# Splitting the post-mixer residual add between the Vector engine and GpSimd

A Trainium2 kernel in raw Bass, reviewed for correctness before it was run.

## The reference

~~~python
import jax, jax.numpy as jnp
from jax import lax
import numpy as np
D_MODEL = 1024
BATCH = 1
SEQ = 1024
DEPTH = 1
CHUNK = 64
Q_BLOCK = 128
N_MIXERS = 3
SB_HEADS = 16
SB_HEAD_DIM = D_MODEL // SB_HEADS
CONV_WIDTH = 3
ML_HEADS = 8
ML_QK_DIM = D_MODEL // (2 * ML_HEADS)
ML_V_DIM = D_MODEL // ML_HEADS
ML_QK_WIDTH = ML_HEADS * ML_QK_DIM
ML_IN_WIDTH = 2 * ML_QK_WIDTH + 2 * D_MODEL + 2 * ML_HEADS
D_FF = ((8 * D_MODEL + 3 * 256 - 1) // (3 * 256)) * 256
N_SB = (DEPTH + 2) // N_MIXERS
N_GC = (DEPTH + 1) // N_MIXERS
N_ML = DEPTH // N_MIXERS
RMS_EPS = 1e-6
kernel_name = "hybrid_stickbreak_conv_mlstm_encoder"
def rmsnorm(x, g):
    xf = x.astype(jnp.float32)
    y = xf * lax.rsqrt(jnp.mean(xf * xf, axis=-1, keepdims=True) + RMS_EPS)
    return (y * g.astype(jnp.float32)).astype(x.dtype)
def stick_breaking_mixer(h, w_qkv, w_o):
    bsz, seq, _ = h.shape
    q, k, v = jnp.split(h @ w_qkv, 3, axis=-1)
    def heads(t):
        return t.reshape(bsz, seq, SB_HEADS, SB_HEAD_DIM).transpose(0, 2, 1, 3)
    q, k, v = heads(q), heads(k), heads(v)
    scale = SB_HEAD_DIM ** -0.5
    outs = []
    for blk in range(seq // Q_BLOCK):
        t0, t1 = blk * Q_BLOCK, (blk + 1) * Q_BLOCK
        z = jnp.einsum('bhqd,bhkd->bhqk', q[:, :, t0:t1], k[:, :, :t1]).astype(jnp.float32) * scale
        before = jnp.arange(t1)[None, :] < jnp.arange(t0, t1)[:, None]
        log_stay = jnp.where(before, jax.nn.log_sigmoid(-z), 0.0)
        log_pass = lax.cumsum(log_stay, axis=3, reverse=True) - log_stay
        a = jnp.where(before, jnp.exp(jax.nn.log_sigmoid(z) + log_pass), 0.0)
        outs.append(jnp.einsum('bhqk,bhkd->bhqd', a.astype(v.dtype), v[:, :, :t1]))
    o = jnp.concatenate(outs, axis=2).transpose(0, 2, 1, 3).reshape(bsz, seq, D_MODEL)
    return o @ w_o
def gated_conv_mixer(h, w_in, conv_w, conv_b, w_out):
    b_gate, c_gate, u = jnp.split(h @ w_in, 3, axis=-1)
    cu = c_gate * u
    y = lax.conv_general_dilated(
        cu, conv_w[:, None, :].astype(cu.dtype), window_strides=(1,),
        padding=[(CONV_WIDTH - 1, 0)], dimension_numbers=('NWC', 'WIO', 'NWC'),
        feature_group_count=D_MODEL) + conv_b
    return (b_gate * y) @ w_out
def _mlstm_chunk_step(carry, inp):
    c_state, n_state, m_state = carry
    qc, kc, vc, igc, lfc = inp
    L = qc.shape[2]
    b = jnp.cumsum(lfc, axis=-1)
    causal = jnp.tril(jnp.ones((L, L), dtype=bool))
    log_d = jnp.where(causal, b[..., :, None] - b[..., None, :] + igc[..., None, :], -jnp.inf)
    m_inter = b + m_state[..., None]
    m_t = jnp.maximum(m_inter, jnp.max(log_d, axis=-1))
    d_mat = jnp.exp(log_d - m_t[..., None])
    inter = jnp.exp(m_inter - m_t)
    s = jnp.einsum('bhtd,bhsd->bhts', qc, kc) * d_mat
    num = jnp.einsum('bhts,bhsv->bhtv', s, vc) + inter[..., None] * jnp.einsum('bhvd,bhtd->bhtv', c_state, qc)
    den = jnp.sum(s, axis=-1) + inter * jnp.einsum('bhd,bhtd->bht', n_state, qc)
    h_out = num / jnp.maximum(jnp.abs(den), jnp.exp(-m_t))[..., None]
    b_last = b[..., -1]
    log_w = b_last[..., None] - b + igc
    m_new = jnp.maximum(b_last + m_state, jnp.max(log_w, axis=-1))
    w = jnp.exp(log_w - m_new[..., None])
    decay = jnp.exp(b_last + m_state - m_new)
    c_new = decay[..., None, None] * c_state + jnp.einsum('bhs,bhsv,bhsd->bhvd', w, vc, kc)
    n_new = decay[..., None] * n_state + jnp.einsum('bhs,bhsd->bhd', w, kc)
    return (c_new, n_new, m_new), h_out
def mlstm_mixer(h, w_in, b_i, b_f, w_out):
    bsz, seq, _ = h.shape
    cuts = [ML_QK_WIDTH, 2 * ML_QK_WIDTH, 2 * ML_QK_WIDTH + D_MODEL,
            2 * ML_QK_WIDTH + 2 * D_MODEL, 2 * ML_QK_WIDTH + 2 * D_MODEL + ML_HEADS]
    q, k, v, o_pre, i_pre, f_pre = jnp.split(h @ w_in, cuts, axis=-1)
    def heads(t, dh):
        return t.reshape(bsz, seq, ML_HEADS, dh).transpose(0, 2, 1, 3).astype(jnp.float32)
    q = heads(q, ML_QK_DIM)
    k = heads(k, ML_QK_DIM) * (ML_QK_DIM ** -0.5)
    v = heads(v, ML_V_DIM)
    ig = (i_pre + b_i).astype(jnp.float32).transpose(0, 2, 1)
    lf = jax.nn.log_sigmoid((f_pre + b_f).astype(jnp.float32)).transpose(0, 2, 1)
    n_chunks = seq // CHUNK
    def chunks(t):
        return jnp.moveaxis(t.reshape(bsz, ML_HEADS, n_chunks, CHUNK, *t.shape[3:]), 2, 0)
    init = (jnp.zeros((bsz, ML_HEADS, ML_V_DIM, ML_QK_DIM), jnp.float32),
            jnp.zeros((bsz, ML_HEADS, ML_QK_DIM), jnp.float32),
            jnp.zeros((bsz, ML_HEADS), jnp.float32))
    _, hs = lax.scan(_mlstm_chunk_step, init, (chunks(q), chunks(k), chunks(v), chunks(ig), chunks(lf)))
    hs = jnp.moveaxis(hs, 0, 2).reshape(bsz, ML_HEADS, seq, ML_V_DIM)
    hs = hs.transpose(0, 2, 1, 3).reshape(bsz, seq, D_MODEL).astype(h.dtype)
    return (jax.nn.sigmoid(o_pre) * hs) @ w_out
def swiglu_ffn(h, w_gu, w_down):
    g, u = jnp.split(h @ w_gu, 2, axis=-1)
    return (jax.nn.silu(g) * u) @ w_down
def setup_inputs(seed: int = 0) -> dict:
    key = jax.random.key(seed)
    ks = jax.random.split(key, 20)
    f32 = jnp.float32
    def dense(k, shape):
        return jax.random.normal(k, shape, f32) * (shape[-2] ** -0.5)
    def gain(k):
        return 1.0 + 0.05 * jax.random.normal(k, (DEPTH, D_MODEL), f32)
    return {
        "x": jax.random.normal(ks[0], (BATCH, SEQ, D_MODEL), f32),
        "ln_mix_pre": gain(ks[1]),
        "ln_mix_post": gain(ks[2]),
        "ln_ffn_pre": gain(ks[3]),
        "ln_ffn_post": gain(ks[4]),
        "sb_w_qkv": dense(ks[5], (N_SB, D_MODEL, 3 * D_MODEL)),
        "sb_w_o": dense(ks[6], (N_SB, D_MODEL, D_MODEL)),
        "gc_w_in": dense(ks[7], (N_GC, D_MODEL, 3 * D_MODEL)),
        "gc_conv_w": jax.random.normal(ks[8], (N_GC, CONV_WIDTH, D_MODEL), f32) * (CONV_WIDTH ** -0.5),
        "gc_conv_b": 0.02 * jax.random.normal(ks[9], (N_GC, D_MODEL), f32),
        "gc_w_out": dense(ks[10], (N_GC, D_MODEL, D_MODEL)),
        "ml_w_in": dense(ks[11], (N_ML, D_MODEL, ML_IN_WIDTH)),
        "ml_b_i": 0.1 * jax.random.normal(ks[12], (N_ML, ML_HEADS), f32),
        "ml_b_f": 3.0 + 0.5 * jax.random.normal(ks[13], (N_ML, ML_HEADS), f32),
        "ml_w_out": dense(ks[14], (N_ML, D_MODEL, D_MODEL)),
        "ffn_w_gu": dense(ks[15], (DEPTH, D_MODEL, 2 * D_FF)),
        "ffn_w_down": dense(ks[16], (DEPTH, D_FF, D_MODEL)),
    }
def reference(x, ln_mix_pre, ln_mix_post, ln_ffn_pre, ln_ffn_post,
              sb_w_qkv, sb_w_o, gc_w_in, gc_conv_w, gc_conv_b, gc_w_out,
              ml_w_in, ml_b_i, ml_b_f, ml_w_out, ffn_w_gu, ffn_w_down):
    for i in range(DEPTH):
        kind, j = i % N_MIXERS, i // N_MIXERS
        hn = rmsnorm(x, ln_mix_pre[i])
        if kind == 0:
            mixed = stick_breaking_mixer(hn, sb_w_qkv[j], sb_w_o[j])
        elif kind == 1:
            mixed = gated_conv_mixer(hn, gc_w_in[j], gc_conv_w[j], gc_conv_b[j], gc_w_out[j])
        else:
            mixed = mlstm_mixer(hn, ml_w_in[j], ml_b_i[j], ml_b_f[j], ml_w_out[j])
        x = x + rmsnorm(mixed, ln_mix_post[i])
        hn = rmsnorm(x, ln_ffn_pre[i])
        x = x + rmsnorm(swiglu_ffn(hn, ffn_w_gu[i], ffn_w_down[i]), ln_ffn_post[i])
    return x
_drawn_inputs = setup_inputs
def setup_inputs(seed=0):
    import zlib
    import numpy as np
    out = dict(_drawn_inputs(seed))
    spreads = {}
    factors = {}
    for name, (base, spread) in spreads.items():
        noise = np.random.default_rng([zlib.crc32(name.encode()), seed]).standard_normal(out[name].shape)
        drawn = base * np.exp(spread * noise) if base else spread * noise
        out[name] = __import__('jax').numpy.asarray(drawn.astype(out[name].dtype))
    for name, factor in factors.items():
        out[name] = (out[name] * factor).astype(out[name].dtype)
    return out
~~~

## The kernel before

This version passed the check below.

Parts that the change does not touch are left out, as marked.

~~~python
from contextlib import ExitStack
import concourse.bass as bass
from concourse import mybir
F32 = mybir.dt.float32
F32R = mybir.dt.float32r
ALU = mybir.AluOpType
ACT = mybir.ActivationFunctionType
P = 128
D = 1024
SEQ = 1024
KT = D // P
NT = SEQ // P
HALF = 512
HD = 64
PAIRS = D // (2 * HD)
D_FF = ((8 * D + 3 * 256 - 1) // (3 * 256)) * 256
NF = D_FF // P
NG = NF // 2
Z_SCALE = HD ** -0.5
EPS = 1e-6
UNITS1 = 4 * PAIRS
UNITS = UNITS1 + 3 * NF
SLOTS = 32
ROW_W = [SEQ - P * r for r in range(NT)]
ROW_AT = [sum(ROW_W[:r]) if r < 4 else sum(ROW_W[4:r]) for r in range(NT)]
A_SIZE = [sum(ROW_W[:4]), sum(ROW_W[4:])]
def row_chunks(r):
    return [(P * r, HALF), (HALF, SEQ)] if r < 4 else [(P * r, SEQ)]
CHUNKS = [(r, a, b, n == len(row_chunks(r)) - 1) for r in range(NT) for n, (a, b) in enumerate(row_chunks(r))]
NCH = len(CHUNKS)
LAST_CHUNK = [max(n for n, c in enumerate(CHUNKS) if c[0] == r) for r in range(NT)]
def z_slot(h, c):
    return 16 * h + (c if c < 8 else 8 + 2 * (c - 8))
Z_SLOT = {z_slot(h, c): (h, c) for h in range(2) for c in range(NCH)}
ROW_SLOT = {z_slot(h, LAST_CHUNK[r]) + 1: (h, r) for h in range(2) for r in range(NT)}
T_SLOT = {}
for _n, _s in enumerate((0, 1, 2, 3)):
    T_SLOT[_s] = [(_n, "prev", 1, 4 + _n)]
for _n, _s in enumerate((6, 8)):
    T_SLOT[_s] = [(4 + _n, "v", 0, 4 * _n)]
for _n in range(8):
    T_SLOT.setdefault(8 + _n, []).append((6 + _n, "lo", 0, _n))
    T_SLOT[24 + _n] = [(18 + _n, "lo", 1, _n)]
for _n, _s in enumerate((16, 18, 20, 22)):
    T_SLOT[_s] = [(14 + _n, "up", 0, 4 + _n)]
POOL_ROWS = [(0, r) for r in range(5, NT)]
AFTER_POOL_ROWS = (1, 0)
T_PER_STEP = 26
T_START = 2 * NT
AV_LAG = 2
def t_index(p, n):
    return T_START - 4 + T_PER_STEP * p + n
def av_index(p, kind, h, j):
    if kind == "prev":
        return 2 * NCH * p - 4 + (j - 4)
    return 2 * NCH * p + NCH * h + (j if kind == "lo" else 8 + j - 4)
ACC_OFF = {"v": 0, "wo": 2, "k": 18, "q": 20}
UNIT_OFF = {"v": 0, "wo": 1, "k": 2, "q": 3}
FILL_KIND = ["v", "wo", "k", "q"]
def acc_base(p):
    return 4 if isinstance(p, int) and p == 0 else 10 + 22 * (p - 1)
def unit_base(p):
    return 2 if isinstance(p, int) and p == 0 else 5 + 4 * (p - 1)
def step_units(p, kind):
    if isinstance(p, int) and p == 0:
        n = {"v": 0, "k": 1, "q": 2}[kind]
        return 4 + 2 * n, 2 + n
    if isinstance(p, int) and p == PAIRS:
        return acc_base(PAIRS - 1) + 18, unit_base(PAIRS - 1) + 2
    return acc_base(p) + ACC_OFF[kind], unit_base(p) + UNIT_OFF[kind]
def unit_parity(p, kind):
    return step_units(p, kind)[1] % 2 if isinstance(p, int) else (UNIT_OFF[kind] + 1) % 2
ACC_END = acc_base(PAIRS - 1) + 2 + 32
T_TRANS = T_START - 4 + T_PER_STEP * PAIRS + 4
T_END = T_TRANS + 2 * NT
def has_unit(p, s):
    if isinstance(p, int) and p == 0:
        return s // 8 != 1
    return s // 8 < 2 if isinstance(p, int) and p == PAIRS - 1 else True
O_SLOT = {2: [(-1, 1, 0, 0)], 3: [(-1, 1, 0, 1)], 6: [(-1, 1, 1, 0)], 7: [(-1, 1, 1, 1)],
          18: [(0, 0, 0, 0)], 19: [(0, 0, 0, 1)], 25: [(0, 0, 1, 0)], 26: [(0, 0, 1, 1)]}
TAIL_O_SLOT = {1: [(-1, 1, 0, 0), (-1, 1, 0, 1)], 5: [(-1, 1, 1, 0), (-1, 1, 1, 1)]}
TAIL, TAIL_SLOTS = 2, 6
def value_halves(s, first, tail):
    return [o for o in (TAIL_O_SLOT if tail else O_SLOT).get(s, []) if not (first and o[0] < 0)]
FIRST_ACC = [("k", 0), ("q", 0), ("k", 1), ("q", 1)]
FIRST_PARTS = {3: [(0, range(0, 2))], 4: [(0, range(2, KT))], 6: [(1, range(0, 5))],
               7: [(1, range(5, KT))],
               NT: [(2, range(KT)), (3, range(KT))]}
NORM = [(0, None, None, None),
        (1, 0, None, None),
        (2, 1, None, None),
        (3, 2, 0, None),
        (None, 3, 1, 0),
        (4, None, 2, 1),
        (5, 4, 3, 2),
        (6, 5, None, 3),
        (7, 6, 4, None),
        (None, 7, 5, 4),
        (None, None, 6, 5),
        (None, None, 7, 6),
        (None, None, None, 7)]
NORM_IN_TAIL = TAIL_SLOTS - TAIL
SQUARES = []
for _i, _row in enumerate(NORM):
    SQUARES += [("mix", _row[0])] * (_row[0] is not None)
    SQUARES += [("x2", NORM[_i - 1][1])] * (_i > 0 and NORM[_i - 1][1] is not None)
FIRST_SPLITS = {5: 1, 8: 2}
FIRST_CHUNKS = {7: 0, 8: 1, 9: 2}
def ring(m):
    return (0, 2, 1)[m % 3]
def square_index(kind, t):
    return NT + SQUARES.index((kind, t))
def encoder_layer(nc, x, g_mix_pre, g_mix_post, g_ffn_pre, g_ffn_post, units, out):
    ctx = ExitStack()
    with ctx:
        def sem(name):
            return ctx.enter_context(nc.semaphore(name))
        def alloc(stack, name, shape, dt=F32):
            return stack.enter_context(nc.sbuf_tensor(name, shape, dt))
        hnT_hi = alloc(ctx, "hnT_hi", [P, KT, SEQ], F32R)
        hnT_lo = alloc(ctx, "hnT_lo", [P, KT, SEQ], F32R)
        acc = alloc(ctx, "acc", [P, NT, D])
        raw = alloc(ctx, "raw", [P, 2, D])
        w_hi01 = alloc(ctx, "w_hi01", [P, 2, D], F32R)
        w_lo01 = alloc(ctx, "w_lo01", [P, 2, D], F32R)
        ident = alloc(ctx, "ident", [P, P])
        keep = alloc(ctx, "keep", [P, P], mybir.dt.bfloat16)
        ss = alloc(ctx, "ss", [P, 4 * NT])
        ms = alloc(ctx, "ms", [P, 3 * NT])
        rstd = alloc(ctx, "rstd", [P, 3 * NT])
        mhalf = alloc(ctx, "mhalf", [P, 1])
        with ExitStack() as one:
            A = [alloc(one, f"A{n}", [P, A_SIZE[n]]) for n in range(2)]
            with ExitStack() as qk:
                q_hi2 = alloc(qk, "q_hi2", [P, 2, SEQ], F32R)
                q_lo = alloc(qk, "q_lo", [P, SEQ], F32R)
                k_a = alloc(qk, "k_a", [P, SEQ], F32R)
                k_b = alloc(qk, "k_b", [P, 2, SEQ], F32R)
                vT = alloc(qk, "vT", [P, SEQ])
                V = alloc(qk, "V", [P, NT, 2, 2, HD], F32R)
                stay = [alloc(qk, "stay0", [P, 1 + SEQ]), alloc(qk, "stay1", [P, 1 + SEQ - P])]
                AT_hi = alloc(qk, "AT_hi", [P, 2, HALF], F32R)
                AT_lo = alloc(qk, "AT_lo", [P, 2, HALF], F32R)
                oT_hi = alloc(qk, "oT_hi", [P, SEQ], F32R)
                oT_lo = alloc(qk, "oT_lo", [P, SEQ], F32R)
                o_part = alloc(qk, "o_part", [P, 2, HALF // 2])
            with ExitStack() as tr:
                g_post_t = alloc(tr, "g_post_t", [P, D])
                g_ffn_t = alloc(tr, "g_ffn_t", [P, D])
                x_in = alloc(tr, "x_in", [P, 2, D])
                hn_t = alloc(tr, "hn_t", [P, 2, D])
                junk_t = alloc(tr, "junk_t", [P, D])
        with ExitStack() as st:
            g_pre_s = alloc(st, "g_pre_s", [P, D])
            hn_s = alloc(st, "hn_s", [P, 2, D])
            junk_s = alloc(st, "junk_s", [P, D])
        with ExitStack() as two:
            w_hi2 = alloc(two, "w_hi2", [P, D], F32R)
            w_lo2 = alloc(two, "w_lo2", [P, D], F32R)
            g_out = alloc(two, "g_out", [P, D])
            sg = alloc(two, "sg", [P, 2, HALF])
            alloc(two, "gap", [P, sum(A_SIZE) - 4 * D])
            y = alloc(two, "y", [P, NT, D])
            h_hi = alloc(two, "h_hi", [P, 2, 2, SEQ], F32R)
            h_lo = alloc(two, "h_lo", [P, 2, 2, SEQ], F32R)
        bank = [ctx.enter_context(nc.psum_tensor(f"bank{n}", [P, HALF], F32)) for n in range(8)]
        ACCB = bank[0:2]
        ZB = bank[2:4]
        TB = bank[4:6]
        OB = bank[6:8]
        FIRST_ACC_B = ACCB + OB
        GATEB, UPB = ZB, OB
        YB = ACCB + TB
        FIRST_GATE_B = [ZB[0], ACCB[0], ZB[1], ACCB[1]]
        OWN = [slice(0, HD), slice(HD, P)]
        OTHER = [OWN[1], OWN[0]]
# ... lines 178 to 181 left out
        LAST_SLOT = 3
# ... lines 183 to 186 left out
        gain3_in = sem("gain3_in")
        x_again = [sem("x_again0"), sem("x_again1")]
        out_done = sem("out_done")
        consts = sem("consts")
# ... lines 191 to 195 left out
        hn_ready = sem("hn_ready")
        mix_scaled = sem("mix_scaled")
        x2_ready = sem("x2_ready")
        t_full = sem("t_full")
        t_hi = sem("t_hi")
# ... lines 201 to 232 left out
        def _(sp):
            for t in range(4):
                sp.dma_start(acc[:, t, :], x_tiles[:, t, :]).then_inc(x_tile[t], 16)
            sp.dma_start(raw[:, 0, :], units[0]).then_inc(raw_in[0], 16)
            for t in range(4, NT):
                sp.dma_start(acc[:, t, :], x_tiles[:, t, :]).then_inc(x_tile[t], 16)
            sp.dma_start(raw[:, 1, :], units[1]).then_inc(raw_in[1], 16)
            with sp.Fori(1, UNITS // 2) as i:
# ... lines 241 to 253 left out
        def _(act):
# ... lines 255 to 268 left out
            for t in range(NT):
                act.wait_ge(x_tile[t], 16)
                if t:
                    act.wait_ge(sq_done, t)
                nc.scalar.activation(junk_s[:, :], acc[:, t, :], ACT.Square,
                                     accum_out=ss[:, t:t + 1]).then_inc(sq_done, 1)
                if t == 3:
# ... lines 276 to 311 left out
            def step(p, par, first=False, proj=True, wo=True, slots=SLOTS):
                tail = slots < SLOTS
                for s in range(slots):
# ... lines 315 to 334 left out
                    if s in Z_SLOT and not tail:
# ... lines 336 to 338 left out
                        R = 16 * p + 8 * h + r
# ... lines 340 to 343 left out
                        nc.scalar.activation(A[r // 4][:, at:at + e - a], ZB[c % 2][:, 0:e - a],
                                             ACT.Sigmoid, scale=Z_SCALE)
                        nc.scalar.activation(stay[r % 2][:, 1 + a - P * r:1 + e - P * r], ZB[c % 2][:, 0:e - a],
                                             ACT.Sigmoid, scale=-Z_SCALE).then_inc(sig_done, 1)
                    if s == 0 and not first and not tail:
                        qk_hi(acc_base(p) - 1, "q", par, 1, ACCB[1])
# ... lines 350 to 376 left out
            def square(kind, t, col):
                act.wait_ge(sq_done, square_index(kind, t))
                nc.scalar.activation(junk_t[:, :], acc[:, t, :], ACT.Square,
                                     accum_out=ss[:, col:col + 1]).then_inc(sq_done, 1)
            def norm(i):
                add, _, _, split = NORM[i]
                if split is not None:
                    for half in range(2):
                        n = T_TRANS + 2 * split + half
                        t_hi_copy(n, hnT_hi[:, 4 * half:4 * half + 4, split * P:(split + 1) * P],
                                  TB[n % 2][:, :].rearrange("p (k c) -> p k c", k=4))
                if add is not None:
                    act.wait_ge(acc_free, ACC_END - 16 + 2 * (add + 1))
                    square("mix", add, NT + add)
            def norm_x2(i):
                t = NORM[i - 1][1] if i else None
                if t is not None:
                    act.wait_ge(x2_ready, t + 1)
                    if t + 2 < NT:
                        act.dma_start(x_in[:, t % 2, :], x_tiles[:, t + 2, :]).then_inc(x_again[t % 2], 16)
                    square("x2", t, 2 * NT + t)
            act.wait_ge(z_full, 2 * NCH * PAIRS)
            act.dma_start(g_post_t[:, :], g_mix_post.partition_broadcast(P)).then_inc(gain2_in, 16)
            act.dma_start(g_ffn_t[:, :], g_ffn_pre.partition_broadcast(P)).then_inc(gain2_in, 16)
            for t in range(2):
                act.dma_start(x_in[:, t, :], x_tiles[:, t, :]).then_inc(x_again[t], 16)
            split_at(0, [(acc_full, ACC_END - 16)])
            step(PAIRS, 0, proj=False, slots=TAIL_SLOTS)
# ... lines 405 to 457 left out
        @block.gpsimd
        def _(pool):
            nc.gpsimd.memset(ident[:, :], 0.0).then_inc(consts, 1)
            nc.gpsimd.memset(mhalf[:, :], -0.5).then_inc(consts, 1)
            for b in range(2):
                nc.gpsimd.memset(stay[b][:, 0:1], 1.0).then_inc(consts, 1)
            nc.gpsimd.memset(keep[:, :], 1.0).then_inc(consts, 1)
            pool.wait_ge(consts, 5)
            nc.gpsimd.affine_select(out=ident[:, :], in_=ident[:, :], compare_op=ALU.not_equal, fill=1.0,
                                    base=0, pattern=[[-1, P]], channel_multiplier=1).then_inc(consts, 1)
            nc.gpsimd.affine_select(out=keep[:, :], in_=keep[:, :], compare_op=ALU.is_gt, fill=0.0,
                                    base=0, pattern=[[1, P]], channel_multiplier=-1).then_inc(consts, 1)
            pool.wait_ge(consts, 7)
            def split_lo(n, slot, raw_slot):
                pool.wait_ge(w_hi_ready, n + 1)
                nc.gpsimd.tensor_tensor(w_lo[slot], raw[:, raw_slot, :], w_hi[slot].bitcast(F32),
                                        ALU.subtract).then_inc(w_ready, 1)
            def inverse_rms(col, count):
                nc.gpsimd.tensor_scalar(ms[:, col:col + 1], ss[:, col:col + 1], 1.0 / D, EPS,
                                        ALU.mult, ALU.add).then_inc(ms_done, 1)
                pool.wait_ge(ms_done, count + 1)
                nc.gpsimd.tensor_tensor(rstd[:, col:col + 1], ms[:, col:col + 1], mhalf[:, :],
                                        ALU.pow).then_inc(rstd_done, 1)
            for t in range(NT):
                pool.wait_ge(sq_done, t + 1)
                inverse_rms(t, t)
                if t == 3:
                    split_lo(0, 0, 0)
            split_lo(1, 1, 1)
            split_lo(2, 0, 0)
            def step(p, first=False):
                for s in range(SLOTS):
                    if first and 8 <= s < 8 + NT:
                        if s == 8:
                            pool.wait_ge(hn_ready, NT)
                        nc.gpsimd.memset(acc[:, s - 8, :], 0.0)
                    if s in Z_SLOT:
                        h, c = Z_SLOT[s]
                        r, a, _, _ = CHUNKS[c]
                        if a == P * r:
                            pool.wait_ge(sig_done, 2 * NCH * p + NCH * h + c + 1)
                            diag = A[r // 4][:, ROW_AT[r]:ROW_AT[r] + P]
                            nc.gpsimd.tensor_tensor(diag, diag, keep[:, :], ALU.mult)
                            diag = stay[r % 2][:, 1:1 + P]
                            nc.gpsimd.affine_select(out=diag, in_=diag, compare_op=ALU.is_gt, fill=1.0, base=0,
                                                    pattern=[[1, P]], channel_multiplier=-1).then_inc(mask_done, 1)
                    if ROW_SLOT.get(s) in POOL_ROWS:
                        h, r = ROW_SLOT[s]
                        R = 16 * p + 8 * h + r
                        pool.wait_ge(scan_done, R + 1)
                        a = A[r // 4][:, ROW_AT[r]:ROW_AT[r] + ROW_W[r]]
                        nc.gpsimd.tensor_tensor(a, a, stay[r % 2][:, 0:ROW_W[r]], ALU.mult).then_inc(row_done, 1)
                    if s % 8 == 1 and has_unit(p, s):
                        kind = FILL_KIND[s // 8]
                        par = 1 - unit_parity(p, kind)
                        split_lo(step_units(p, kind)[1] + 1, par, par)
            step(0, first=True)
            with pool.Fori(0, PAIRS // 2 - 1) as i:
                for u in range(2):
                    step(2 * i + 1 + u)
            step(PAIRS - 1)
            split_lo(UNITS1, ring(0), 0)
            for i, (add, scale, _, _) in enumerate(NORM):
                if add is not None:
                    pool.wait_ge(sq_done, square_index("mix", add) + 1)
                    inverse_rms(NT + add, square_index("mix", add))
                t = NORM[i - 1][1] if i else None
                if t is not None:
                    pool.wait_ge(sq_done, square_index("x2", t) + 1)
                    inverse_rms(2 * NT + t, square_index("x2", t))
                if scale is not None:
                    t = scale
                    pool.wait_ge(mix_scaled, t + 1)
                    pool.wait_ge(x_again[t % 2], 16 * (t // 2 + 1))
                    nc.gpsimd.tensor_tensor(acc[:, t, :], acc[:, t, :], x_in[:, t % 2, :],
                                            ALU.add).then_inc(x2_ready, 1)
                if i in FIRST_SPLITS:
                    m = FIRST_SPLITS[i]
                    split_lo(UNITS1 + m, ring(m), m % 2)
            def h_lo_chunk(g, e, par, c):
                n = 4 * g + 2 * e + c
                pool.wait_ge(h_hi_ready, n + 1)
                cols = slice(c * HALF, (c + 1) * HALF)
                nc.gpsimd.tensor_tensor(h_lo[:, par, e, cols], sg[:, c, :], h_hi[:, par, e, cols].bitcast(F32),
                                        ALU.subtract).then_inc(h_ready, 1)
            h_lo_chunk(0, 0, 0, 0)
            split_lo(UNITS1 + 3, ring(3), 1)
            h_lo_chunk(0, 0, 0, 1)
            split_lo(UNITS1 + 4, ring(4), 0)
            pool.wait_ge(hn_ready, 2 * NT)
            pool.wait_ge(t_lo, T_END)
            nc.gpsimd.memset(y[:, :, :], 0.0).then_inc(y_zero, 1)
            for c in range(2):
                h_lo_chunk(0, 1, 0, c)
            with pool.Fori(0, (NG - 1) // 2) as i:
                for u in range(2):
                    g, par, m_mod = 2 * i + 1 + u, (1 + u) % 2, (4 + 6 * u) % 3
                    base = UNITS1 + 6 * g - 2
                    for off in (1, 2, 3):
                        split_lo(base + off, ring(m_mod + off), off % 2)
                    for off in (4, 5, 6, None):
                        e, c = (0, 0) if off == 4 else (0, 1) if off == 5 else (1, 0) if off == 6 else (1, 1)
                        h_lo_chunk(g, e, par, c)
                        if off:
                            split_lo(base + off, ring(m_mod + off), off % 2)
            split_lo(UNITS - 1, LAST_SLOT, 1)
            for t in range(NT):
                pool.wait_ge(ysq_done, 2 * t + 2)
                nc.gpsimd.tensor_tensor(ss[:, 3 * NT + t:3 * NT + t + 1], ss[:, 2 * t:2 * t + 1],
                                        ss[:, 2 * t + 1:2 * t + 2], ALU.add).then_inc(ms_done, 1)
                pool.wait_ge(ms_done, 3 * NT + 2 * t + 1)
                nc.gpsimd.tensor_scalar(ms[:, t:t + 1], ss[:, 3 * NT + t:3 * NT + t + 1], 1.0 / D, EPS,
                                        ALU.mult, ALU.add).then_inc(ms_done, 1)
                pool.wait_ge(ms_done, 3 * NT + 2 * t + 2)
                nc.gpsimd.tensor_tensor(rstd[:, t:t + 1], ms[:, t:t + 1], mhalf[:, :],
                                        ALU.pow).then_inc(rstd_done, 1)
                if t % 2:
                    pool.wait_ge(y_scaled, t)
                    nc.gpsimd.tensor_tensor(y[:, t - 1, :], y[:, t - 1, :], acc[:, t - 1, :],
                                            ALU.add).then_inc(even_out, 1)
        @block.vector
        def _(dve):
            def t_lo_sub(index, out_ap, in_ap, hi_ap):
                dve.wait_ge(t_hi, index + 1)
                nc.vector.tensor_tensor(out_ap, in_ap, hi_ap.bitcast(F32), ALU.subtract).then_inc(t_lo, 1)
            def norm_lo(index, t, half):
                ks, cols = slice(4 * half, 4 * half + 4), slice(t * P, (t + 1) * P)
                t_lo_sub(index, hnT_lo[:, ks, cols], TB[index % 2][:, :].rearrange("p (k c) -> p k c", k=4),
                         hnT_hi[:, ks, cols])
            dve.wait_ge(gain_in, 16)
            for t in range(NT + 1):
                if t < NT:
                    dve.wait_ge(rstd_done, t + 1)
                    if t >= 2:
                        dve.wait_ge(t_full, 2 * (t - 1))
                    nc.vector.scalar_tensor_tensor(out=hn_s[:, t % 2, :], in0=acc[:, t, :],
                                                   scalar=rstd[:, t:t + 1], in1=g_pre_s[:, :],
                                                   op0=ALU.mult, op1=ALU.mult).then_inc(hn_ready, 1)
                if t:
                    norm_lo(2 * t - 2, t - 1, 0)
                    norm_lo(2 * t - 1, t - 1, 1)
            def qk_lo(hi_count, kind, par, c, src):
                dve.wait_ge(acc_hi, hi_count)
                cols = slice(c * HALF, (c + 1) * HALF)
                for h in range(2):
                    hi = q_hi2[OWN[h], h, cols] if kind == "q" else k_tile(h, par)[OWN[h], cols]
                    lo = q_lo[OWN[h], cols] if kind == "q" else k_tile(h, par)[OTHER[h], cols]
                    sub = nc.vector.tensor_tensor(lo, src[OWN[h], :], hi.bitcast(F32), ALU.subtract)
                sub.then_inc(acc_free, 1)
            for n, (kind, c) in enumerate(FIRST_ACC):
                qk_lo(n + 1, kind, 0, c, FIRST_ACC_B[n])
            def out_add(index, t, c):
                dve.wait_ge(acc_full, index + 1)
                cols = slice(c * HALF, (c + 1) * HALF)
                nc.vector.tensor_tensor(acc[:, t, cols], ACCB[c][:, :], acc[:, t, cols],
                                        ALU.add).then_inc(acc_free, 1)
            def o_add(p, dp, h, half_q, half):
                dve.wait_ge(o_half, 8 * (p + dp) + 4 * h + 2 * half_q + half + 1)
                nc.vector.tensor_tensor(o_part[OWN[h], half, :], OB[half_q][0:HD, half * 256:half * 256 + 256],
                                        o_part[OWN[h], half, :], ALU.add).then_inc(o_sum, 1)
            def o_lo_sub(p, dp, h, half_q, half):
                dve.wait_ge(o_hi, 8 * (p + dp) + 4 * h + 2 * half_q + half + 1)
                cols = slice(HALF * half_q + 256 * half, HALF * half_q + 256 * half + 256)
                nc.vector.tensor_tensor(oT_lo[OWN[h], cols], o_part[OWN[h], half, :],
                                        oT_hi[OWN[h], cols].bitcast(F32), ALU.subtract).then_inc(o_lo, 1)
            def projections(p, par, s, first, proj):
# ... lines 624 to 628 left out
                    qk_lo(4 * p + 4 + 3, "q", 1 - par, 0, ACCB[0])
            def step(p, par, first=False, proj=True, wo=True, slots=SLOTS):
                tail = slots < SLOTS
                for s in range(slots):
                    if not tail and wo and 8 <= s <= 16:
                        index = step_units(p, "wo")[0]
                        if s == 8:
                            dve.wait_ge(acc_free, index)
                        if s > 8:
                            out_add(index + 2 * (s - 9) + 1, s - 9, 1)
                        if s < 16:
                            out_add(index + 2 * (s - 8), s - 8, 0)
                    row = ROW_SLOT.get(s) if not tail else None
                    if row:
                        h, r = row
                        R = 16 * p + 8 * h + r
                        row_w, st = ROW_W[r], stay[r % 2]
                        dve.wait_ge(mask_done, R + 1)
                        dve.wait_ge(sig_done, 2 * NCH * p + NCH * h + LAST_CHUNK[r] + 1)
                        live = st[:, 1:1 + row_w]
                        nc.vector.tensor_tensor_scan(live, live, live, 1.0, ALU.mult,
                                                     ALU.bypass).then_inc(scan_done, 1)
                    for n, kind, h, j in T_SLOT.get(s, []):
                        g = t_index(p, n)
                        b = n % 2
                        if kind == "v" and not tail:
                            t_lo_sub(g, V[:, j:j + 4, :, 1, :],
                                     TB[b][:, :].rearrange("p (k h c) -> p k h c", k=4, h=2),
                                     V[:, j:j + 4, :, 0, :])
                        elif kind != "v" and not (kind == "prev" and first):
                            w = P * (min(j, 3) + 1 if kind == "lo" else j - 3)
                            t_lo_sub(g, AT_lo[:, b, 0:w], TB[b][:, 0:w], AT_hi[:, b, 0:w])
                    if not tail:
                        projections(p, par, s, first, proj)
                    if row and row not in POOL_ROWS:
                        if row == AFTER_POOL_ROWS:
                            dve.wait_ge(row_done, R)
                        dve.wait_ge(scan_done, R + 1)
                        a = A[row[1] // 4][:, ROW_AT[row[1]]:ROW_AT[row[1]] + row_w]
                        nc.vector.tensor_tensor(a, a, st[:, 0:row_w], ALU.mult).then_inc(row_done, 1)
                    if not tail:
                        for o in value_halves(s - 1, first, tail):
                            o_lo_sub(p, *o)
                    for o in value_halves(s, first, tail):
                        o_add(p, *o)
                    if tail and s >= TAIL:
                        norm(s - TAIL)
                    if tail:
                        for o in value_halves(s, first, tail):
                            o_lo_sub(p, *o)
            step(0, 0, first=True, wo=False)
            with dve.Fori(0, PAIRS // 2 - 1) as i:
                for u in range(2):
                    step(2 * i + 1 + u, (1 + u) % 2)
            step(PAIRS - 1, 1, proj=False)
            def norm(i):
                add, scale, normed, split = NORM[i]
                if i == 0:
                    dve.wait_ge(acc_free, ACC_END - 16)
                if add is not None:
                    for c in range(2):
                        out_add(ACC_END - 16 + 2 * add + c, add, c)
                if scale is not None:
                    t = scale
                    if t == 0:
                        dve.wait_ge(gain2_in, 32)
                    dve.wait_ge(rstd_done, square_index("mix", t) + 1)
                    nc.vector.scalar_tensor_tensor(out=acc[:, t, :], in0=acc[:, t, :],
                                                   scalar=rstd[:, NT + t:NT + t + 1], in1=g_post_t[:, :],
                                                   op0=ALU.mult, op1=ALU.mult).then_inc(mix_scaled, 1)
                if normed is not None:
                    t = normed
                    dve.wait_ge(rstd_done, square_index("x2", t) + 1)
                    if t >= 2:
                        dve.wait_ge(t_full, T_TRANS + 2 * (t - 1))
                    nc.vector.scalar_tensor_tensor(out=hn_t[:, t % 2, :], in0=acc[:, t, :],
                                                   scalar=rstd[:, 2 * NT + t:2 * NT + t + 1],
                                                   in1=g_ffn_t[:, :], op0=ALU.mult,
                                                   op1=ALU.mult).then_inc(hn_ready, 1)
                if split is not None:
                    for half in range(2):
                        norm_lo(T_TRANS + 2 * split + half, split, half)
            step(PAIRS, 0, proj=False, wo=False, slots=TAIL_SLOTS)
            for i in range(NORM_IN_TAIL, len(NORM)):
                norm(i)
            def ffn_chunk(g, e, par, c):
                n = 4 * g + 2 * e + c
                dve.wait_ge(sg_ready, n + 1)
                gate_b = FIRST_GATE_B[2 * e + c] if isinstance(g, int) and g == 0 else GATEB[c]
                nc.vector.tensor_tensor(sg[:, c, :], gate_b[:, :], sg[:, c, :], ALU.mult).then_inc(silu_ready, 1)
                dve.wait_ge(silu_ready, n + 1)
                nc.vector.tensor_tensor(sg[:, c, :], UPB[c][:, :], sg[:, c, :], ALU.mult).then_inc(prod_ready, 1)
            for e in range(2):
                for c in range(2):
                    ffn_chunk(0, e, 0, c)
            dve.wait_ge(y_zero, 1)
            def y_add(g, k):
                n = 16 * g + k
                dve.wait_ge(y_full, n + 1)
                cols = slice((k % 2) * HALF, (k % 2 + 1) * HALF)
                nc.vector.tensor_tensor(y[:, k // 2, cols], YB[k % 4][:, :], y[:, k // 2, cols],
                                        ALU.add).then_inc(y_free, 1)
            with dve.Fori(0, (NG - 1) // 2) as i:
                for u in range(2):
                    g, par = 2 * i + 1 + u, (1 + u) % 2
                    for c in range(2):
                        ffn_chunk(g, 0, par, c)
                    for c in range(2):
                        ffn_chunk(g, 1, par, c)
                    dve.wait_ge(prod_ready, 4 * g + 4)
                    for k in range(16):
                        y_add(g - 1, k)
            dve.wait_ge(y_free, 16 * (NG - 1))
            dve.wait_ge(gain3_in, 16)
            def scale_out(t, cols):
                dve.wait_ge(rstd_done, 3 * NT + t + 1)
                nc.vector.scalar_tensor_tensor(out=y[:, t, cols], in0=y[:, t, cols], scalar=rstd[:, t:t + 1],
                                               in1=g_out[:, cols], op0=ALU.mult, op1=ALU.mult).then_inc(y_scaled, 1)
            def add_out(t, cols, count):
                dve.wait_ge(y_scaled, count)
                nc.vector.tensor_tensor(y[:, t, cols], y[:, t, cols], acc[:, t, cols],
                                        ALU.add).then_inc(odd_out, 1)
            for t in range(NT):
                y_add(NG - 1, 2 * t)
                y_add(NG - 1, 2 * t + 1)
                if t:
                    scale_out(t - 1, slice(0, D))
                if t > 1 and t % 2 == 1:
                    add_out(t - 2, slice(0, D), t - 1)
            for c in range(2):
                cols = slice(c * HALF, (c + 1) * HALF)
                scale_out(NT - 1, cols)
                add_out(NT - 1, cols, NT + c)
        @block.tensor
        def _(pe):
            def project_tiles(c, slot, kts, dst):
                for kt in kts:
                    wh = w_hi[slot][:, kt * P:(kt + 1) * P]
                    wl = w_lo[slot][:, kt * P:(kt + 1) * P]
                    cols = slice(c * HALF, (c + 1) * HALF)
                    nc.tensor.matmul(dst[:, :], wh, hnT_hi[:, kt, cols], start=(kt == 0), stop=False)
# ... lines 770 to 828 left out
            def step(p, par, first=False, proj=True, wo=True, slots=SLOTS):
                tail = slots < SLOTS
                for s in range(slots):
# ... lines 832 to 853 left out
                    if not tail:
                        fill(p, s, 0, proj, wo)
                    elif s >= TAIL and NORM[s - TAIL][0] is not None:
                        out_last(NORM[s - TAIL][0], 0)
                    for n, kind, h, j in T_SLOT.get(s, []):
# ... lines 859 to 892 left out
                    if not tail:
                        fill(p, s, 1, proj, wo)
                    elif s >= TAIL and NORM[s - TAIL][0] is not None:
                        out_last(NORM[s - TAIL][0], 1)
            step(0, 0, first=True, wo=False)
# ... lines 898 to 920 left out
            for i in range(NORM_IN_TAIL - 1, len(NORM) - 1):
                add, t = NORM[i + 1][0], NORM[i][2]
                if add is not None:
                    for c in range(2):
                        out_last(add, c)
                if t is not None:
                    pe.wait_ge(hn_ready, NT + t + 1)
                    for half in range(2):
# ... lines 929 to 965 left out
def kernel(**inputs):
# ... lines 967 to 997 left out
    args = [nc.dram_tensor(n, t.shape, _mybir.dt.from_np(t.dtype), kind="ExternalInput").ap()
            for n, t in arrays.items()]
    args.append(nc.dram_tensor("out_0", a["x"].shape, _mybir.dt.float32, kind="ExternalOutput").ap())
# ... lines 1001 to 1004 left out
~~~

## The change

After the mixer output of a row tile is scaled by its inverse RMS and gain, the input `x` is added to give the residual stream. GpSimd did this add for all eight tiles. The change lets the Vector engine do it for the first and last tile (`X_ADD_DVE = [0, 7]`), directly after its own scaling, which removes a hand-over to the slower engine at both ends of the normalisation pipeline. Tiles 1 to 6 stay on GpSimd, and `x2_ready` still counts the finished tiles for the Scalar engine.

~~~diff
--- before.py
+++ after.py
@@ -99,8 +99,9 @@
         (None, 7, 5, 4),
         (None, None, 6, 5),
         (None, None, 7, 6),
         (None, None, None, 7)]
+X_ADD_DVE = [0, 7]
 NORM_IN_TAIL = TAIL_SLOTS - TAIL
 SQUARES = []
 for _i, _row in enumerate(NORM):
     SQUARES += [("mix", _row[0])] * (_row[0] is not None)
@@ -524,9 +525,9 @@
                 t = NORM[i - 1][1] if i else None
                 if t is not None:
                     pool.wait_ge(sq_done, square_index("x2", t) + 1)
                     inverse_rms(2 * NT + t, square_index("x2", t))
-                if scale is not None:
+                if scale is not None and scale not in X_ADD_DVE:
                     t = scale
                     pool.wait_ge(mix_scaled, t + 1)
                     pool.wait_ge(x_again[t % 2], 16 * (t // 2 + 1))
                     nc.gpsimd.tensor_tensor(acc[:, t, :], acc[:, t, :], x_in[:, t % 2, :],
@@ -695,8 +696,13 @@
                     dve.wait_ge(rstd_done, square_index("mix", t) + 1)
                     nc.vector.scalar_tensor_tensor(out=acc[:, t, :], in0=acc[:, t, :],
                                                    scalar=rstd[:, NT + t:NT + t + 1], in1=g_post_t[:, :],
                                                    op0=ALU.mult, op1=ALU.mult).then_inc(mix_scaled, 1)
+                    if t in X_ADD_DVE:
+                        dve.wait_ge(mix_scaled, t + 1)
+                        dve.wait_ge(x_again[t % 2], 16 * (t // 2 + 1))
+                        nc.vector.tensor_tensor(acc[:, t, :], acc[:, t, :], x_in[:, t % 2, :],
+                                                ALU.add).then_inc(x2_ready, 1)
                 if normed is not None:
                     t = normed
                     dve.wait_ge(rstd_done, square_index("x2", t) + 1)
                     if t >= 2:
~~~

## The check

The check is the build for the chip, then a run in the instruction-level simulator with its race detector on. The run must end, and the outputs must be finite and agree with the reference within bounds. The ways it can end:

A. it passes
B. a data race: two accesses to the same memory (SBUF, PSUM or DRAM) that nothing orders, a PSUM bank conflict among them
C. a semaphore race: a wait that different increments can meet, or an increment or clear that is not ordered with a wait and can change what the wait sees
D. deadlock or hang: instructions wait on each other for ever, whether the build finds the cycle, the simulator stops, or the run times out
E. NaN or inf turns up in an output or on the way
F. wrong values: finite, but they differ from the reference by more than the check allows
G. a read of memory that was never written or still holds another tile's data, or an access out of bounds
H. the build refuses the kernel: no space, an operand or instruction that the hardware rules do not allow, or a check of the builder such as low-precision accumulation
I. the chip stops the program with an error

## The review, before the run

**What changed hands.** `x2_ready` had one producer, GpSimd, which incremented it once per tile in program order. It now has two: DVE for t = 0 and 7, GpSimd for t = 1 to 6. ACT still waits `act.wait_ge(x2_ready, t + 1)`, so value t + 1 must mean that tiles 0..t are all done. That holds only if the eight increments are ordered across the two engines.

**Handover 0 → 1: ordered.** The GpSimd add of tile 1 waits for `mix_scaled` ≥ 2. DVE gives that increment in `norm(2)`, after its add of tile 0 in `norm(1)`. The kernel already relies on a later DVE increment covering earlier DVE work: `qk_lo` puts `then_inc` on the last of two subtractions only.

**Handover 6 → 7: least trusted.** `SQUARES` gives these indices: mix6 = 18, x2_4 = 19, mix7 = 20, x2_5 = 21, x2_6 = 22, x2_7 = 23.

GpSimd at i = 8 first does three things in order:
- the inverse RMS for mix7, which takes `rstd_done` to 21;
- the inverse RMS for x2_5, which takes it to 22;
- the add of tile 6, which increments `x2_ready`.

DVE in `norm(9)` starts tile 7 with these waits:
- `rstd_done` ≥ 21, which GpSimd gives before its add of tile 6;
- its own `mix_scaled` ≥ 8;
- `x_again[1]` ≥ 64. ACT issues that DMA in the x2 step for t = 5, after `x2_ready` ≥ 6, so it proves the add of tile 5 and not of tile 6.

Earlier DVE waits in `norm(8)` are the two `acc_full` counts in `out_add`, `rstd_done` ≥ 19 and ≥ 20, plus a `t_full` count for earlier transposes. None follows the add of tile 6.

With `x2_ready` at 6, either GpSimd tile 6 or DVE tile 7 can make it 7. ACT's wait for t = 6 is `x2_ready` ≥ 7, so either increment can meet it. If DVE comes first, ACT squares `acc[:, 6, :]` while GpSimd is still adding into it.

The timing gives no comfort. The Trainium skill's GPSIMD Engine Reference puts a two-input op near 2.6 cycles per element, so 1024 elements take about 2.2 µs, after the x2_5 square and inverse RMS. The tile 7 DMA starts beside that square and has a fixed cost of about 2 µs plus 512 KiB of transfer. The two finish close together. In the old code both increments came from GpSimd in program order.

**Checked and found safe.**
- DVE read after write on `acc[:, t, :]`: `dve.wait_ge(mix_scaled, t + 1)` stands between the scale and the add.
- `x_in` arrival: 16 for t = 0 and 64 for t = 7 match four loads per slot.
- `x_in[0]` reuse: ACT refills it for tile 2 after `x2_ready` ≥ 1, which only the DVE add of tile 0 can give.
- An early tile 7 increment cannot satisfy the wait for 6, because DVE needs the DMA that follows that wait.
- Normed reads of tiles 0 and 7 follow through ACT's square and `rstd_done`.
- Total count is still 8: two from DVE and six from GpSimd.
- Deadlock: DVE's wait on `x_again[1]` needs ACT and the GpSimd add of tile 5, whose scaling DVE issued in `norm(7)`. No cycle.
- Overlay: `x_in` lies under `y`. The `y` memset waits for `hn_ready` ≥ 16, which comes after the DVE add of tile 7.
- Operands: two SBUF fp32 inputs starting at partition 0, legal on DVE. The add itself is unchanged numerically, and nothing unwritten is read.

The same missing order could be reported as a data race on `acc[:, 6, :]`, but the ambiguous wait is the more direct report.

A 9%, B 11%, C 75%, D 1%, E 1%, F 2%, G 0%, H 1%, I 0%.

Forecast: C

## The result

The version failed with a semaphore race.

~~~text
SemaphoreRace: Activation (I-1651) waits for semaphore $124 x2_ready >= 7, which can be met by Pool (I-2532) (incremented it to 7) and also by DVE (I-4028) (incremented it to 8): on hardware the wait may pass after either.
~~~

## The repair

A later version passed the same check. Against the failing version:

~~~diff
--- before.py
+++ after.py
@@ -37,20 +37,20 @@
 for _n, _s in enumerate((0, 1, 2, 3)):
     T_SLOT[_s] = [(_n, "prev", 1, 4 + _n)]
 for _n, _s in enumerate((6, 8)):
     T_SLOT[_s] = [(4 + _n, "v", 0, 4 * _n)]
 for _n in range(8):
     T_SLOT.setdefault(8 + _n, []).append((6 + _n, "lo", 0, _n))
     T_SLOT[24 + _n] = [(18 + _n, "lo", 1, _n)]
 for _n, _s in enumerate((16, 18, 20, 22)):
     T_SLOT[_s] = [(14 + _n, "up", 0, 4 + _n)]
-POOL_ROWS = [(0, r) for r in range(5, NT)]
-AFTER_POOL_ROWS = (1, 0)
+POOL_ROWS = [(0, 6), (0, 7)]
+AFTER_POOL_ROWS = [(1, 0), (0, 0)]
 T_PER_STEP = 26
 T_START = 2 * NT
 AV_LAG = 2
 def t_index(p, n):
     return T_START - 4 + T_PER_STEP * p + n
 def av_index(p, kind, h, j):
     if kind == "prev":
         return 2 * NCH * p - 4 + (j - 4)
     return 2 * NCH * p + NCH * h + (j if kind == "lo" else 8 + j - 4)
@@ -94,19 +94,18 @@
         (None, 3, 1, 0),
         (4, None, 2, 1),
         (5, 4, 3, 2),
         (6, 5, None, 3),
         (7, 6, 4, None),
         (None, 7, 5, 4),
         (None, None, 6, 5),
         (None, None, 7, 6),
         (None, None, None, 7)]
-X_ADD_DVE = [0, 7]
 NORM_IN_TAIL = TAIL_SLOTS - TAIL
 SQUARES = []
 for _i, _row in enumerate(NORM):
     SQUARES += [("mix", _row[0])] * (_row[0] is not None)
     SQUARES += [("x2", NORM[_i - 1][1])] * (_i > 0 and NORM[_i - 1][1] is not None)
 FIRST_SPLITS = {5: 1, 8: 2}
 FIRST_CHUNKS = {7: 0, 8: 1, 9: 2}
 def ring(m):
     return (0, 2, 1)[m % 3]
@@ -520,19 +519,19 @@
             split_lo(UNITS1, ring(0), 0)
             for i, (add, scale, _, _) in enumerate(NORM):
                 if add is not None:
                     pool.wait_ge(sq_done, square_index("mix", add) + 1)
                     inverse_rms(NT + add, square_index("mix", add))
                 t = NORM[i - 1][1] if i else None
                 if t is not None:
                     pool.wait_ge(sq_done, square_index("x2", t) + 1)
                     inverse_rms(2 * NT + t, square_index("x2", t))
-                if scale is not None and scale not in X_ADD_DVE:
+                if scale is not None:
                     t = scale
                     pool.wait_ge(mix_scaled, t + 1)
                     pool.wait_ge(x_again[t % 2], 16 * (t // 2 + 1))
                     nc.gpsimd.tensor_tensor(acc[:, t, :], acc[:, t, :], x_in[:, t % 2, :],
                                             ALU.add).then_inc(x2_ready, 1)
                 if i in FIRST_SPLITS:
                     m = FIRST_SPLITS[i]
                     split_lo(UNITS1 + m, ring(m), m % 2)
             def h_lo_chunk(g, e, par, c):
@@ -656,19 +655,19 @@
                             t_lo_sub(g, V[:, j:j + 4, :, 1, :],
                                      TB[b][:, :].rearrange("p (k h c) -> p k h c", k=4, h=2),
                                      V[:, j:j + 4, :, 0, :])
                         elif kind != "v" and not (kind == "prev" and first):
                             w = P * (min(j, 3) + 1 if kind == "lo" else j - 3)
                             t_lo_sub(g, AT_lo[:, b, 0:w], TB[b][:, 0:w], AT_hi[:, b, 0:w])
                     if not tail:
                         projections(p, par, s, first, proj)
                     if row and row not in POOL_ROWS:
-                        if row == AFTER_POOL_ROWS:
+                        if row in AFTER_POOL_ROWS and not (isinstance(R, int) and R == 0):
                             dve.wait_ge(row_done, R)
                         dve.wait_ge(scan_done, R + 1)
                         a = A[row[1] // 4][:, ROW_AT[row[1]]:ROW_AT[row[1]] + row_w]
                         nc.vector.tensor_tensor(a, a, st[:, 0:row_w], ALU.mult).then_inc(row_done, 1)
                     if not tail:
                         for o in value_halves(s - 1, first, tail):
                             o_lo_sub(p, *o)
                     for o in value_halves(s, first, tail):
                         o_add(p, *o)
@@ -691,23 +690,18 @@
                         out_add(ACC_END - 16 + 2 * add + c, add, c)
                 if scale is not None:
                     t = scale
                     if t == 0:
                         dve.wait_ge(gain2_in, 32)
                     dve.wait_ge(rstd_done, square_index("mix", t) + 1)
                     nc.vector.scalar_tensor_tensor(out=acc[:, t, :], in0=acc[:, t, :],
                                                    scalar=rstd[:, NT + t:NT + t + 1], in1=g_post_t[:, :],
                                                    op0=ALU.mult, op1=ALU.mult).then_inc(mix_scaled, 1)
-                    if t in X_ADD_DVE:
-                        dve.wait_ge(mix_scaled, t + 1)
-                        dve.wait_ge(x_again[t % 2], 16 * (t // 2 + 1))
-                        nc.vector.tensor_tensor(acc[:, t, :], acc[:, t, :], x_in[:, t % 2, :],
-                                                ALU.add).then_inc(x2_ready, 1)
                 if normed is not None:
                     t = normed
                     dve.wait_ge(rstd_done, square_index("x2", t) + 1)
                     if t >= 2:
                         dve.wait_ge(t_full, T_TRANS + 2 * (t - 1))
                     nc.vector.scalar_tensor_tensor(out=hn_t[:, t % 2, :], in0=acc[:, t, :],
                                                    scalar=rstd[:, 2 * NT + t:2 * NT + t + 1],
                                                    in1=g_ffn_t[:, :], op0=ALU.mult,
                                                    op1=ALU.mult).then_inc(hn_ready, 1)
~~~

## Which parts matter

Each of these was run through the same check:

- the repair without its part at lines 46 to 47 (from `POOL_ROWS = [(0, r) for r in range(5, NT)]`) of the failing version: passed the check
- the repair without its part at lines 103 to 103 (from `X_ADD_DVE = [0, 7]`) of the failing version: passed the check
- the repair without its part at lines 665 to 665 (from `if row == AFTER_POOL_ROWS:`) of the failing version: passed the check
- only the part of the repair at lines 529 to 529 (from `if scale is not None and scale not in X_ADD_DVE:`) of the failing version: failed with a data race ("RaceCondition: Single-core race (core 0) / READ(acc) without proper synchronization with prior op WRITE(acc) which is DVE instruction #770, but this READ is only synchronized with DVE instructions through #769. / Prior Instruction I-3956 : DVE TensorTensor wait:S[x_again0]>=16 out=[dt.float32@acc_set:[[8192, 128], [1, 1024]]] in=[dt.float32@acc_set:[[8192, 128], [1, 1024]], dt.float32@x_in_set:[[2048, 128], [1, 1024]]] op=AluOpType.add  update:S[x2_ready]++1")
- only the part of the repair at lines 700 to 704 (from `if t in X_ADD_DVE:`) of the failing version: deadlocked ("DeadlockException: Deadlock detected! / simulate(): machine quiescent with 16 timeline(s) still parked — deadlock: /   core 0 I-1582: parked on SemWait { wait: SyncWait { sync_type: semaphore, id: 124, ant_name: Some("x2_ready"), wait_mode: sem_ge_imm, wait_value: Some(1), wait_reg: None }, receive_overhead_ns: 4 }")
- only the part of the repair at lines 46 to 47 (from `POOL_ROWS = [(0, r) for r in range(5, NT)]`) of the failing version: failed with a semaphore race, as before

## Why

**The fault.** The change gives `x2_ready` two producers. DVE increments it for tiles 0 and 7, and GpSimd increments it for tiles 1 to 6. ACT still reads it as a running count, in `act.wait_ge(x2_ready, t + 1)`. Value 7 must therefore mean that tile 6 is finished, so tile 7's increment has to come after tile 6's.

Nothing makes it do so. By `SQUARES`, the square of mix 7 has index 20, x2 of tile 5 has 21, and x2 of tile 6 has 22. GpSimd's trip i = 8 runs in this order:
- the inverse RMS of mix 7, which brings `rstd_done` to 21;
- the inverse RMS of x2 tile 5, which brings it to 22;
- the add of tile 6, with its increment.

DVE starts tile 7 in `norm(9)`. It waits there for three things:
- `rstd_done` >= 21, which GpSimd gives before the tile 6 add;
- `mix_scaled` >= 8, which is DVE's own increment;
- `x_again[1]` >= 64. ACT issues that DMA at t = 5, after `x2_ready` >= 6, so it covers the adds up to tile 5 and not tile 6's.

Once the count is 6, either engine can bring it to 7. The tool saw GpSimd reach 7 and DVE reach 8, and found that either could meet ACT's wait for 7, which is the wait for t = 6.

The version before was ordered twice over. GpSimd made both increments in program order. Its tile 7 add in i = 9 also stood behind the wait for x2 tile 6's square, `sq_done` >= 23, and ACT issues that square only after its wait for 7. DVE's tile 7 add skips that gate.

The 0 to 1 handover is ordered. GpSimd adds tile 1 in i = 2, after waiting for x2 tile 0's square. ACT issues that square after `x2_ready` >= 1, which only DVE's tile 0 add can supply.

**The repair.** Two parts act together. One restores `if scale is not None:` on GpSimd, and the other deletes the block under `if t in X_ADD_DVE:` on DVE. `x2_ready` then has a single producer again. This cures the fault by taking away the second producer; it does not hide the wait from the checker.

The runs of single parts show that neither is enough alone:
- **GpSimd line alone:** tiles 0 and 7 are added by both engines. The run fails with a data race on `acc` against the DVE add that waits `x_again0` >= 16, which is tile 0's. The message does not name the reading engine.
- **DVE deletion alone:** no instruction increments `x2_ready` for tile 0. ACT parks on `x2_ready` >= 1, before the square of x2 tile 0. GpSimd's first increment is tile 1's add in i = 2, which comes after its wait for that same square. The run deadlocks.

**Unrelated lines.** The repair passed without the `POOL_ROWS` and `AFTER_POOL_ROWS` part, without the removal of `X_ADD_DVE = [0, 7]` (by then an unused constant), and without the line 665 part. The `POOL_ROWS` part alone failed as before. The two acting parts on their own were not run, but they leave the earlier passing version plus an unused constant.

**Not settled.** Leaving out the `POOL_ROWS` part, or the line 665 part, makes the row test in the `row_done` code never true, so that wait disappears. Both variants still passed. The lines shown give one order that remains: before row (1, 0) DVE waits for `mask_done` >= R + 1, which GpSimd increments at slot 16, after its product of row (0, 7) at slot 15. Keeping DVE's adds with a wait for `rstd_done` >= `square_index("x2", 6) + 1` before tile 7's add would also order the increments by the code shown; not run.

## On a chip

Yes, it could do harm: if DVE's tile 7 increment came first, ACT could square `acc[:, 6, :]` while GpSimd was still adding `x` to it, and tile 6's rows could get a wrong inverse RMS, which nothing in the lines shown would catch. This rests on the code and on the Trainium skill's page "Trainium Architecture — The Big Picture", which says that engines run in parallel and synchronise only through semaphores. No chip run is shown, and in the simulated run GpSimd came first.

## The review in hindsight

The review was right in letter and in place. The deciding step was asking what each of tile 7's waits proves: "so it proves the add of tile 5 and not of tile 6", beside `rstd_done` >= 21 placed before GpSimd's tile 6 add. From that it named the exact wait, `x2_ready` >= 7, and the two engines that the tool named.

One argument was weaker than the code allows. For the 0 to 1 handover it leaned on "a later DVE increment covering earlier DVE work". A firmer chain was in view: GpSimd waits for x2 tile 0's square before adding tile 1, and ACT issues that square only after `x2_ready` >= 1. The same chain explains the old safety at 6 to 7, which the review put down to program order alone.

## What to carry to other kernels

When work moves from one engine to another, list every semaphore that the moved instruction increments and ask whether it still has one producer. If waits read a semaphore as a running count and stop at every value, as ACT's waits for `x2_ready` >= t + 1 do here, each increment needs a chain of waits behind the one before it, at every point where the producer changes. Check each wait before the moved instruction for the exact item it proves: here the waits covered tile 5, and the count needed tile 6. Moving the work back takes edits on both engines, since one alone gave a data race and the other a deadlock.
